# A change to a kernel

A Trainium2 kernel in raw Bass. Each change is traced through the code before it is run; then its result is given, and at the end why.

## The inputs

From the reference program:

~~~python
D_MODEL = 2048
BATCH = 1
SEQ = 256
DEPTH = 2
N_MIXERS = 2
EPS = 1e-6
CHUNK = 128
GMLP_WIDTH = D_MODEL
GMLP_GROUP = 128
GMLP_GROUPS = GMLP_WIDTH // GMLP_GROUP
HEAD_DIM = 128
HEADS_PER_GROUP = D_MODEL // 256
DILATION_CONFIGS = ((128, 1), (512, 4), (2048, 16))
N_DIL = len(DILATION_CONFIGS)
ATTN_WIDTH = HEADS_PER_GROUP * HEAD_DIM
QKV_WIDTH = 3 * N_DIL * ATTN_WIDTH
ROT_DIM = HEAD_DIM // 4
ROPE_THETA = 500000.0
FFN_DIM = 5632
CONV_WIDTH = 3
kernel_name = "hybrid_gmlp_dilated_attn_convffn"
_drawn_inputs = setup_inputs
def setup_inputs(seed: int = 0) -> dict:
    key = jax.random.key(seed)
    ks = jax.random.split(key, 24)
    n_a = (DEPTH + 1) // 2
    n_b = DEPTH // 2
    f32 = jnp.float32
    def dense(k, shape, fan_in):
        return jax.random.normal(k, shape, f32) * (fan_in ** -0.5)
    def gain(k, shape):
        return 1.0 + 0.02 * jax.random.normal(k, shape, f32)
    return {
        "x": jax.random.normal(ks[0], (BATCH, SEQ, D_MODEL), f32),
        "a_ln": gain(ks[1], (n_a, D_MODEL)),
        "a_w_in": dense(ks[2], (n_a, D_MODEL, 2 * GMLP_WIDTH), D_MODEL),
        "a_sgu_ln_g": gain(ks[3], (n_a, GMLP_WIDTH)),
        "a_sgu_ln_b": 0.02 * jax.random.normal(ks[4], (n_a, GMLP_WIDTH), f32),
        "a_w_s": dense(ks[5], (n_a, GMLP_GROUPS, CHUNK, CHUNK), CHUNK),
        "a_b_s": gain(ks[6], (n_a, GMLP_GROUPS, CHUNK)),
        "a_w_out": dense(ks[7], (n_a, GMLP_WIDTH, D_MODEL), GMLP_WIDTH),
        "b_ln": gain(ks[8], (n_b, D_MODEL)),
        "b_w_qkv": dense(ks[9], (n_b, D_MODEL, QKV_WIDTH), D_MODEL),
        "b_w_o": dense(ks[10], (n_b, ATTN_WIDTH, D_MODEL), ATTN_WIDTH),
        "ffn_ln": gain(ks[11], (DEPTH, D_MODEL)),
        "ffn_w_gate": dense(ks[12], (DEPTH, D_MODEL, FFN_DIM), D_MODEL),
        "ffn_w_up": dense(ks[13], (DEPTH, D_MODEL, FFN_DIM), D_MODEL),
        "ffn_conv_w": dense(ks[14], (DEPTH, CONV_WIDTH, FFN_DIM), CONV_WIDTH),
        "ffn_conv_b": 0.02 * jax.random.normal(ks[15], (DEPTH, FFN_DIM), f32),
        "ffn_w_down": dense(ks[16], (DEPTH, FFN_DIM, D_MODEL), FFN_DIM),
        "final_ln": gain(ks[17], (D_MODEL,)),
    }
def setup_inputs(seed=0):
    import zlib
    import numpy as np
    out = dict(_drawn_inputs(seed))
    spreads = {}
    factors = {'a_ln': 3.035,
     'a_sgu_ln_g': 7.091,
     'a_sgu_ln_b': 6.998,
     'a_b_s': 4.583,
     'b_ln': 8.0,
     'ffn_ln': 3.277,
     'ffn_conv_b': 4.669,
     'final_ln': 2.82}
    for name, (base, spread) in spreads.items():
        noise = np.random.default_rng([zlib.crc32(name.encode()), seed]).standard_normal(out[name].shape)
        drawn = base * np.exp(spread * noise) if base else spread * noise
        out[name] = __import__('jax').numpy.asarray(drawn.astype(out[name].dtype))
    for name, factor in factors.items():
        out[name] = (out[name] * factor).astype(out[name].dtype)
    return out
~~~

## The kernel

This version passes the check below. Parts that the changes do not touch are left out, as marked.

~~~python
from contextlib import ExitStack
import numpy as np
import concourse.bass as bass
from concourse import mybir
F32 = mybir.dt.float32
F32R = mybir.dt.float32r
BF16 = mybir.dt.bfloat16
ACT = mybir.ActivationFunctionType
ALU = mybir.AluOpType
AX_X = mybir.AxisListType.X
P = 128
S = 256
D = 2048
KT = D // P
FFN = 5632
FB = FFN // P
HEADS = 8
GROUPS = 3
E = 128
CHUNK = 128
EPS = 1e-6
ROT = E // 4
HALF = ROT // 2
# ... lines 24 to 26 left out
UT = 8
RING = 4
AHEAD = 2
UC = UT * P
U_V = 0
U_U = U_V + KT * KT // UT
U_AO = U_U + KT * KT // UT
# ... lines 34 to 41 stand in the diff
P_U = 0
P_AO = P_U + KT // 2
# ... lines 44 to 50 stand in the diff
X_LOADS = KT // 2
SQUARED_AT = {6: (0, 1), 7: (2,), 8: (3, 4), 9: (5,), 10: (6, 7)}
COLS = 4 * P
BLOCKS = D // COLS
BLOCK_UNITS = KT * 4 // UT
SKEW = 32
LINE = 256
LAST_UNITS = FB * 4 // UT
ENDING = RING
FIRST = 4 * KT // UT
FIRST_KT = UT // 2
# ... lines 62 to 67 left out
ADDED_QKV = 2 * (KT // 2)
ADDED_F1 = 3 * (KT // 2)
GAINS = {1: C_FLN, 2: C_BLN, 3: C_FLN + KT}
NORM_PAIRS = KT // 2
# ... lines 72 to 81 left out
SC = 2 * Q0
def by_parity(ap):
    return ap.rearrange("p (i r) -> p r i", r=2)
def parities(ap):
    return ap.rearrange("p (r i) -> p r i", r=2)
def trunk(nc, w_stream, x_t, gain_d, vecs_d, ln_row, ws_t, bs_row, mask_d, rope_d, fin_row, out):
    with ExitStack() as ctx:
        def sb(name, shape, dt=F32):
            return ctx.enter_context(nc.sbuf_tensor(name, shape, dt))
        def sem(name):
            return ctx.enter_context(nc.semaphore(name))
# ... lines 93 to 102 left out
        X = nc.alloc_sbuf_tensor_at("X", [P, KT, 2 * S], F32R, offset=x_at)
# ... lines 104 to 106 left out
        tok_std = sb("tok_std", [P, 2])
        tok_rinv = sb("tok_rinv", [P, 2])
# ... lines 109 to 115 left out
        rinv = sb("rinv", [P, S])
        std = sb("std", [P, S])
        ssum = sb("ssum", [P, 2 * S])
        sq = sb("sq", [P, 2, S])
        mean_w = sb("mean_w", [P, P])
        eps = sb("eps", [P, 1])
        hc = sb("hc", [P, 2, S])
        tsum = sb("tsum", [P, 2, S])
# ... lines 124 to 127 left out
        ident = sb("ident", [P, P])
# ... lines 129 to 133 left out
        def place(name, at, shape, dt=F32):
            assert at + int(np.prod(shape[1:])) * 4 <= arena_bytes
            return nc.alloc_sbuf_tensor_at(name, shape, dt, offset=arena_at + at)
        hid = [place("hid0", 0, [P, FB, 2 * S], F32R), place("hid1", LINE - SKEW, [P, FB, 2 * S], F32R)]
        BLK = S * 4
        V = place("V", 0, [P, 2, D])
        U = place("U", KT * BLK, [P, KT, S])
        GX = place("GX", 2 * KT * BLK, [P, KT, 2 * S], F32R)
        at = 4 * KT * BLK
# ... lines 143 to 146 left out
        ln_bias = place("ln_bias", 3 * KT * BLK + D * 4, [P, D])
        warm_r = place("warm_r", 2 * KT * BLK, [P, 2 * S], F32R)
        warm_b = place("warm_b", 2 * KT * BLK + 2 * BLK, [P, 2 * S], BF16)
        OX = place("OX", 0, [P, HEADS, 2 * S], F32R)
# ... lines 151 to 166 stand in the diff
        Z = nc.alloc_sbuf_tensor_at("Z", [P, 2, D], F32, offset=x_at)
        y_junk = nc.alloc_sbuf_tensor_at("y_junk", [P, 2, COLS], F32, offset=x_at + 2 * D * 4)
        fin_gain = nc.alloc_sbuf_tensor_at("fin_gain", [P, D], F32, offset=x_at + 3 * D * 4)
        acc = [ctx.enter_context(nc.psum_tensor(f"acc{i}", [P, 2, 2 * S], F32)) for i in range(2)]
        sc_ps = ctx.enter_context(nc.psum_tensor("sc_ps", [P, 3, 512], F32))
# ... lines 172 to 178 stand in the diff
        raw_half = sem("raw_half")
        hi_half = sem("hi_half")
# ... lines 181 to 192 left out
        units_done = sem("units_done")
# ... lines 194 to 197 left out
        hcopied = sem("hcopied")
        pair_summed = sem("pair_summed")
        half_added = sem("half_added")
        pair_taken = sem("pair_taken")
# ... lines 202 to 205 left out
        ss_clear = sem("ss_clear")
        ss_added = sem("ss_added")
        ms_ready = sem("ms_ready")
# ... lines 209 to 215 stand in the diff
        v_summed = sem("v_summed")
        v_shift_ready = sem("v_shift_ready")
# ... lines 218 to 235 left out
        swapped = sem("swapped")
        rope_sin = sem("rope_sin")
# ... lines 238 to 245 stand in the diff
        exped = sem("exped")
        rsum_inv = sem("rsum_inv")
        normed = sem("normed")
        p_turned = sem("p_turned")
        pt_ready = sem("pt_ready")
        attended = sem("attended")
        o_hi = sem("o_hi")
        o_ready = sem("o_ready")
# ... lines 254 to 268 left out
        def by_tile(ap):
            return ap.rearrange("p (a b) -> p a b", a=4)
# ... lines 271 to 277 stand in the diff
        def mixed_of(g):
            return V[:, :, P * g:P * (g + 1)]
        def mixed_pair(j):
            return V[:, :, 2 * P * j:2 * P * (j + 1)].rearrange("p n (g t) -> p g n t", g=2)
        def over(ap, n):
            return ap[:, None, :].broadcast_to([P, n, S])
        block = ctx.enter_context(nc.Block())
        @block.sync
        def _(sp):
            def load(u, q, slot):
                sp.dma_start(raw[slot][:, :], w_stream[u, :, :]).then_inc(raw_landed[slot], 16)
# ... lines 289 to 363 left out
        def _(act):
            def split_step(first, s, rounds=0):
                c = first + s + AHEAD
                slot, q = c % RING, rounds + c // RING
                act.wait_ge(raw_landed[slot], 16 * q + 16)
                wait_pos(act, units_done, RING * rounds + (c + 1 - RING))
                nc.scalar.activation(placed(w_hi, slot, c), raw[slot][:, :], ACT.Copy).then_inc(hi_ready, 1)
# ... lines 371 to 387 left out
            def rms(n):
                act.wait_ge(ms_ready, n + 1)
                act.wait_ge(cleared, 4)
                nc.scalar.activation(std[:, :], misc[:, 0:S], ACT.Sqrt, bias=eps[:, :]).then_inc(rms_ready, 1)
# ... lines 392 to 435 left out
            def ffn_evac(layer, pair, j, stage, s, done):
# ... lines 437 to 441 left out
                if stage == 1:
                    act.wait_ge(pair_taken, taken)
                    settled()
                    nc.scalar.activation(conv[:, :], gu[:, 0, 2:S + 2], ACT.Identity,
                                         bias=vecs[:, one(cv + 3 * FB + j)],
                                         scale=vecs[:, one(cv + 2 * FB + j)]).then_inc(tap2, 1)
# ... lines 448 to 454 left out
            def ffn(layer, u0, p0, ud, pd):
                if layer == 0:
                    rms(1)
                else:
                    for s in range(4, 12):
# ... lines 460 to 462 left out
                        for c, stage in DEEP_STAGES.get(s, ()):
                            if stage == 0:
                                wait_pos(act, pair_summed, p0 + c)
# ... lines 466 to 473 left out
                with act.Fori(2 * layer, FB // 2) as i:
                    for s in range(4, 12):
                        c = s // 4 - 1
                        split_step(u0, s, rounds=2 * i)
# ... lines 478 to 488 stand in the diff
                for s in range(4, BLOCKS * LAST_UNITS):
                    if U_D1 + s + AHEAD < UNITS:
                        split_step(U_D1, s)
                    if s % LAST_UNITS < 2 and s >= LAST_UNITS:
                        y_square(s // LAST_UNITS - 1, s % LAST_UNITS)
                nc.scalar.activation(tsum[:, 0, 0:1], eps[:, :], ACT.Sqrt).then_inc(rms_ready, 1)
# ... lines 495 to 499 left out
            nc.scalar.activation(std[:, 0:1], eps[:, :], ACT.Copy).then_inc(rms_ready, 1)
            act.wait_ge(gain_landed, 16)
            def x_high(kt):
                act.wait_ge(x_landed[kt // 2], 16)
                nc.scalar.activation(X[:, kt, 0:S], h[:, kt, :], ACT.Copy, scale=gain[:, kt:kt + 1]).then_inc(x_hi, 1)
            x_high(0)
            act.wait_ge(raw_half, 16)
            nc.scalar.activation(placed(w_hi, 0, 0, 0, UC // 2), raw[0][:, 0:UC // 2], ACT.Copy).then_inc(hi_half, 1)
            x_high(1)
            act.wait_ge(raw_landed[0], 16)
            nc.scalar.activation(placed(w_hi, 0, 0, UC // 2, UC), raw[0][:, UC // 2:UC], ACT.Copy).then_inc(hi_ready, 1)
# ... lines 511 to 514 left out
            for s in range(X_LOADS - AHEAD, BLOCKS * BLOCK_UNITS + 4):
                split_step(U_V, s)
                for i in SQUARED_AT.get(s, ()):
                    wait_pos(act, ss_added, i - 1)
# ... lines 519 to 525 stand in the diff
                    v_evac(0, 0)
                    v_evac(0, 1)
# ... lines 528 to 532 left out
            for k in range(4, KT * KT // UT + 4):
# ... lines 534 to 543 left out
                for jg in range(NORM_PAIRS):
                    if k == gx_step(jg):
                        act.wait_ge(gated, jg + 1)
                        act.wait_ge(v_normed, 2 * BLOCKS)
                        nc.scalar.activation(GX[:, pair_of(jg), 0:S], U[:, pair_of(jg), :], ACT.Copy).then_inc(gx_hi, 1)
# ... lines 549 to 552 left out
            with act.Fori(1, KT // 4) as i:
                for s in range(4, 12):
                    c = s // 4 - 1
                    split_step(U_AO, s, rounds=2 * i)
# ... lines 557 to 570 stand in the diff
                    wait_pos(act, roped, gi)
                    nc.scalar.activation(swap[0:HALF, :, :], QK[par][2 * HALF:3 * HALF, m, :, :], ACT.Copy)\
# ... lines 573 to 583 stand in the diff
                    nc.scalar.activation(sm[:, a:b], sm[:, a:b], ACT.Exp, bias=nmax[:, t:t + 1],
                                         accum_out=rsum[:, t:t + 1]).then_inc(exped, 1)
# ... lines 586 to 627 stand in the diff
                    c = s // 2 - 1
                    split_step(U_WO, s, rounds=i)
                    if s % 2:
                        residual(3, P_WO + 2 * i + c, 2 * i + c)
# ... lines 632 to 636 left out
        def _(dve):
            def split_step(first, s, rounds=0):
                c = first + s + AHEAD
                slot = c % RING
                dve.wait_ge(hi_ready, RING * rounds + c + 1)
                nc.vector.tensor_tensor(placed(w_lo, slot, c), raw[slot][:, :], placed(w_hi, slot, c), ALU.subtract)\
                    .then_inc(lo_ready, 1)
            def sum_pair(pair, s, added):
                dve.wait_ge(hcopied, pair + 1 - added)
                nc.vector.tensor_tensor(tsum[:, :, :], hc[:, :, :], acc[s][:, :, S:2 * S], ALU.add)\
                    .then_inc(pair_summed, 1)
            def inverse_rms(n):
                dve.wait_ge(rms_ready, n + 2)
                to, source = rinv[:, :], std[:, :]
                if n == 2:
                    to, source = parities(to), by_parity(source)
                nc.vector.reciprocal(to, source).then_inc(rinv_ready, 1)
                dve.wait_ge(rinv_ready, n + 1)
# ... lines 655 to 698 left out
            def ffn(layer, u0, p0, ud, pd):
# ... lines 700 to 708 left out
                with dve.Fori(layer, FB // 2) as i:
                    for s in range(4, 12):
                        c = s // 4 - 1
                        split_step(u0, s, rounds=2 * i)
# ... lines 713 to 724 stand in the diff
                if c < BLOCKS - 1 or t:
                    dve.wait_ge(units_done, U_D1 + LAST_UNITS * (c + 1))
                else:
                    dve.wait_ge(first_half_done, 1)
                dve.wait_ge(h_turned, NORM_PAIRS)
                nc.vector.tensor_tensor(turned_h(t, c), by_tile(acc[c % 2][:, t, :]), turned_h(t, c), ALU.add)\
                    .then_inc(y_added, 1)
            def y_gain(c, t):
                dve.wait_ge(fin_landed, 16)
                dve.wait_ge(y_added, 2 * c + t + 1)
                nc.vector.tensor_tensor(by_tile(Z[:, t, COLS * c:COLS * (c + 1)]), turned_h(t, c),
                                        by_tile(fin_gain[:, COLS * c:COLS * (c + 1)]), ALU.mult).then_inc(y_gained, 1)
            def y_out(t):
                dve.wait_ge(fin_rms[t], 1)
                nc.vector.reciprocal(fin_rinv[:, t:t + 1], fin_std[:, t:t + 1]).then_inc(fin_rinv_ready[t], 1)
# ... lines 740 to 854 left out
            with dve.Fori(1, KT // 4) as i:
                for s in range(4, 12):
                    c = s // 4 - 1
                    split_step(U_AO, s, rounds=2 * i)
                    if s % 4 == 0:
# ... lines 860 to 876 stand in the diff
                    dve.wait_ge(swapped, 2 * gi + 2)
                    nc.vector.tensor_tensor(swap[0:rows, :, :], swap[0:rows, :, :],
                                            rope[0:rows, 1, None, :].broadcast_to([rows, 2, S]), ALU.mult)\
                        .then_inc(rope_sin, 1)
                    nc.vector.tensor_tensor(QK[par][0:rows, m, :, :], QK[par][0:rows, m, :, :],
                                            rope[0:rows, 0, None, :].broadcast_to([rows, 2, S]), ALU.mult)\
                        .then_inc(rope_cos, 1)
                    dve.wait_ge(rope_sin, gi + 1)
                    dve.wait_ge(rope_cos, gi + 1)
                    nc.vector.tensor_tensor(QK[par][0:rows, m, :, :], QK[par][0:rows, m, :, :], swap[0:rows, :, :],
                                            ALU.add).then_inc(roped, 1)
            def mask_scores(h_):
                dve.wait_ge(mask_landed, 16)
                dve.wait_ge(scored, h_ + 1)
                for a, b, c in score_parts:
                    nc.vector.scalar_tensor_tensor(sm[:, a:b], sc_flat[:, c:c + b - a], float(E) ** -0.5, mask[:, a:b],
                                                   ALU.mult, ALU.add).then_inc(masked, 1)
                for t, (a, b, _) in enumerate(score_parts):
                    dve.wait_ge(masked, 2 * h_ + t + 1)
                    nc.vector.reduce_max(nmax[:, t:t + 1], sm[:, a:b], AX_X, negate=True).then_inc(maxed, 1)
            def normalize(h_):
                dve.wait_ge(exped, 2 * h_ + 2)
                nc.vector.reciprocal(rrec[:, :], rsum[:, :]).then_inc(rsum_inv, 1)
                dve.wait_ge(rsum_inv, h_ + 1)
                for t, (a, b, _) in enumerate(score_parts):
                    nc.vector.tensor_scalar(sm[:, a:b], sm[:, a:b], rrec[:, t:t + 1], None, ALU.mult)\
# ... lines 903 to 934 stand in the diff
                for s in range(2, 6):
                    c = s // 2 - 1
                    if s % 2 == 0:
                        residual(3, P_WO + 2 * i + c, 2 * i + c, c, U_WO + 4 * i + 2 * (c + 1))
# ... lines 939 to 946 left out
        def _(pe):
            def multiply(u, slot, tiles, needs=None):
                pe.wait_ge(lo_ready, u + 1)
                for n, (bank, moving, kt, first, last) in enumerate(tiles):
                    if needs:
                        needs(kt)
                    hi = w_hi[slot][:, n * P:(n + 1) * P]
                    lo = w_lo[slot][:, n * P:(n + 1) * P]
                    nc.tensor.matmul(bank, hi, moving[:, kt, :], start=first, stop=False)
                    op = nc.tensor.matmul(bank[:, S:2 * S], lo, moving[:, kt, 0:S], start=False, stop=last)
                op.then_inc(units_done, 1)
            def tiles_of(pair_set, moving, k_tiles, n):
                at = [n * UT + t for t in range(UT)]
                return [(acc[pair_set][:, a // k_tiles, :], moving, a % k_tiles, a % k_tiles == 0,
                         a % k_tiles == k_tiles - 1) for a in at]
            def token_unit(u, slot, pair_set, moving, k0, k_tiles, needs=None, half=None):
                if half is None:
                    pe.wait_ge(lo_ready, u + 1)
                for j in range(2):
                    if half is not None:
                        pe.wait_ge((lo_half, lo_ready)[j], 1)
                    kt = k0 + j
                    if needs:
                        needs(kt)
                    hi, lo = (placed(w, slot, u, COLS * j, COLS * (j + 1)) for w in (w_hi, w_lo))
                    for t in range(2):
                        bank = acc[pair_set][:, t, :]
                        xh, xl = moving[:, kt, P * t:P * (t + 1)], moving[:, kt, S + P * t:S + P * (t + 1)]
                        nc.tensor.matmul(bank, xh, hi, start=(kt == 0), stop=False)
                        nc.tensor.matmul(bank, xl, hi, start=False, stop=False)
                        op = nc.tensor.matmul(bank, xh, lo, start=False, stop=(kt == k_tiles - 1))
                op.then_inc(units_done, 1)
            def two_pairs(u, pair, moving, k_tiles, needs=None, after=None):
                per = 2 * k_tiles // UT
                for n in range(2 * per):
                    if n % per == 0:
                        wait_pos(pe, pair_summed, pair + n // per - 1)
# ... lines 984 to 987 left out
            def mean_square(n):
                pe.wait_ge(ss_added, NORM_PAIRS * (n + 1))
                for b in range(2):
# ... lines 991 to 996 stand in the diff
                for k in range(FIRST):
                    p, at = k % 2, k // 2 * FIRST_KT
                    if k < 2:
                        wait_pos(pe, pair_summed, pair + p - 1)
# ... lines 1001 to 1022 left out
            def last_down():
# ... lines 1024 to 1036 left out
                for t in range(2):
                    for n in range(LAST_UNITS - ENDING, LAST_UNITS):
# ... lines 1039 to 1041 left out
                        for j in range(2):
                            kt = 2 * n + j
# ... lines 1044 to 1053 left out
            def down(layer, ud, pd):
                with pe.Fori(0, 2) as i:
                    pe.wait_ge(hid_ready, FB * (layer + 1))
                    for c in range(4):
                        wait_pos(pe, pair_summed, pd + 4 * i + c - 1)
                        for n in range(11):
                            def needs(kt, c=c, n=n):
# ... lines 1061 to 1068 left out
            for u in range(BLOCKS * BLOCK_UNITS):
                c = u // BLOCK_UNITS
                if c > 1 and u % BLOCK_UNITS == 0:
                    pe.wait_ge(v_gelued, 2 * (c - 1))
# ... lines 1073 to 1084 stand in the diff
                        pe.wait_ge(v_gelued, 6 + k // 2)
                    wait_pos(pe, pair_summed, P_U + k // 4 - 1)
                multiply(U_U + k, k % RING, tiles_of(k // 4 % 2, X, KT, k % 4))
# ... lines 1088 to 1096 left out
            def gx_needed(kt):
                if kt % 2 == 0:
                    pe.wait_ge(gx_ready, kt // 2 + 1)
# ... lines 1100 to 1122 stand in the diff
                for a, b, c in score_parts:
                    for n in range((b - a) // P):
# ... lines 1125 to 1170 stand in the diff
                for t, (bank, moving, kt, first, last_tile) in zip(kts, out_tiles(n, kts)):
                    hi, lo = w_hi[n][:, t * P:(t + 1) * P], w_lo[n][:, t * P:(t + 1) * P]
# ... lines 1173 to 1190 stand in the diff
            multiply(U_WO + 3, 3, out_tiles(3, range(HEADS)))
            with pe.Fori(1, KT // 4) as i:
                two_pairs(U_WO + 4 * i, P_WO + 2 * i, OX, HEADS)
            product(U_F1, P_F1, FB, X, KT, normed_ready(3), 3, deep=True, turn=h_turn)
            last_down()
def blocks(w):
    k, n = w.shape
    return w.reshape(k // P, P, n // P, P).transpose(2, 0, 1, 3)
def head_order():
    first, second, rest = list(range(HALF)), list(range(HALF, ROT)), list(range(ROT, E))
    return first + rest[:HALF] + second + rest[HALF:]
def by_depth(w):
    first = w[:4].reshape(2, 2, KT // FIRST_KT, FIRST_KT, P, P).transpose(2, 0, 3, 1, 4, 5)
    return np.concatenate([first.reshape(4, KT, P, P), w[4:]])
def by_tokens(w):
    return w.reshape(w.shape[0] // 4, 4, w.shape[1], P, P).transpose(0, 2, 1, 3, 4)
def stream(a_w_in, a_w_out, b_w_qkv, b_w_o, gate, up, down):
    w_in = blocks(a_w_in)
# ... lines 1209 to 1217 stand in the diff
    return v.reshape(-1, P).T
def rope_table():
    inv = np.float32(THETA) ** (-np.arange(0, ROT, 2, dtype=np.float32) / np.float32(ROT))
    ang = (np.arange(S, dtype=np.float32)[:, None] * inv[None, :].astype(np.float32)).T
# ... lines 1222 to 1262 left out
~~~

## The check

Each version is built for the chip and then run in the instruction-level simulator with its race detector on. The run must end, and the outputs must be finite and agree with the reference within bounds. A version can fail by a data race, a semaphore race, a deadlock, NaN or inf, wrong values, a read of memory that it has not written, or a refusal by the build. The simulator fills memory that was never written with NaN and refuses most reads of bytes that still belong to an earlier tile.

## Change 1, to the kernel above

~~~diff
--- before.py
+++ after.py
@@ -34,8 +34,13 @@
 U_F0 = U_AO + KT * KT // UT
 U_D0 = U_F0 + 2 * FB * KT // UT
 U_QKV = U_D0 + KT * FB // UT
-HEAD_UNITS = 3 * GROUPS * KT // UT
-U_WO = U_QKV + HEADS * HEAD_UNITS
+V_TILES = 4
+V_BLOCKS = HEADS * GROUPS // V_TILES
+V_UNITS = V_TILES * KT // UT
+HEAD_UNITS = 2 * GROUPS * KT // UT
+U_HEADS = U_QKV + (V_BLOCKS - 1) * V_UNITS
+U_VLAST = U_HEADS + HEADS * HEAD_UNITS
+U_WO = U_VLAST + V_UNITS
 U_F1 = U_WO + KT * HEADS // UT
 U_D1 = U_F1 + 2 * FB * KT // UT
 UNITS = U_D1 + KT * FB // UT
@@ -44,7 +49,7 @@
 P_F0 = P_AO + KT // 2
 P_D0 = P_F0 + FB
 P_QKV = P_D0 + KT // 2
-HEAD_PAIRS = 5
+HEAD_PAIRS = GROUPS
 P_WO = P_QKV + HEADS * HEAD_PAIRS
 P_F1 = P_WO + KT // 2
 P_D1 = P_F1 + FB
@@ -151,16 +156,15 @@
         at = HEADS * 2 * BLK
         QK = [place(f"QK{i}", at + i * 6 * BLK, [P, GROUPS, 2, S]) for i in range(2)]
         at += 12 * BLK
-        VT = [place(f"VT{i}", at + i * 3 * BLK, [P, GROUPS, 2, P]) for i in range(2)]
-        at += 6 * BLK
-        vrow = place("vrow", at, [P, GROUPS, S])
-        swap = place("swap", at + 3 * BLK, [P, 2, S])
-        rope = place("rope", at + 5 * BLK, [P, 2, S])
-        at += 7 * BLK
+        VA = place("VA", at, [P, 2, HEADS * GROUPS * E])
+        at += 2 * HEADS * GROUPS * E * 4
+        swap = place("swap", at, [P, 2, S])
+        rope = place("rope", at + 2 * BLK, [P, 2, S])
+        at += 4 * BLK
         sm = place("sm", at, [P, SC])
-        pt = place("pt", at + SC * 4, [P, SC])
-        mask = place("mask", at + 2 * SC * 4, [P, SC])
-        at += 3 * SC * 4
+        pt = [place(f"pt{i}", at + (1 + i) * SC * 4, [P, SC]) for i in range(2)]
+        mask = place("mask", at + 3 * SC * 4, [P, SC])
+        at += 4 * SC * 4
         nmax = place("nmax", at, [P, 2])
         rsum = place("rsum", at + 32, [P, 2])
         rrec = place("rrec", at + 64, [P, 2])
@@ -172,7 +176,7 @@
         sc_flat = sc_ps[:, :, :].rearrange("p b c -> p (b c)")
         misc = ctx.enter_context(nc.psum_tensor("misc", [P, 512], F32))
         mix_ps = [sc_ps[:, 2, 0:S], misc[:, 0:S]]
-        out_ps = sc_ps[:, 0, 0:S]
+        out_ps = [sc_ps[:, 2, 0:S], misc[:, 0:S]]
         score_parts = ((0, Q0, 0), (Q0, SC, Q0))
         turned = [sc_ps[:, 0, :], sc_ps[:, 1, :], sc_ps[:, 2, :], misc[:, :]]
         raw_landed = [sem(f"raw_landed{i}") for i in range(RING)]
@@ -209,7 +213,6 @@
         rms_ready = sem("rms_ready")
         rinv_ready = sem("rinv_ready")
         gelued = sem("gelued")
-        tok_ms = sem("tok_ms")
         tok_rms = sem("tok_rms")
         tok_rinv_ready = sem("tok_rinv_ready")
         v_gelued = sem("v_gelued")
@@ -238,8 +241,7 @@
         rope_cos = sem("rope_cos")
         roped = sem("roped")
         swap_clear = sem("swap_clear")
-        vh_turned = sem("vh_turned")
-        vh_ready = sem("vh_ready")
+        va_ready = [sem(f"va_ready{t}") for t in range(2)]
         scored = sem("scored")
         masked = sem("masked")
         maxed = sem("maxed")
@@ -271,7 +273,7 @@
         def vec(c):
             return vecs[:, c:c + 1]
         def placed(tiles, slot, u, a=0, b=UC):
-            at = SKEW // 4 if u < U_U else 0
+            at = SKEW // 4 if u < U_U or U_QKV <= u < U_HEADS or U_VLAST <= u < U_WO else 0
             return tiles[slot][:, at + a:at + b]
         def by_chunk(ap):
             return ap.rearrange("p g (n t) -> p g n t", n=2)
@@ -478,11 +480,11 @@
                         ffn_evac(layer, p0 + 2 * i + c, 2 * i + c, s % 4, c, u0 + 8 * i + 4 * (c + 1))
                 def down(i, s):
                     c = s // 11 - 1
-                    split_step(ud, s, rounds=11 * i)
+                    split_step(ud + 44 * i, s)
                     if c >= 0 and s % 11 == 0:
                         residual(2, pd + 4 * i + c, 4 * i + c)
                 if layer == 0:
-                    with act.Fori(0, 2) as i:
+                    for i in range(2):
                         for s in range(4, 48):
                             down(i, s)
             def last_down():
@@ -519,7 +521,6 @@
                     nc.scalar.activation((tsum, hc)[i % 2][:, :, :], h[:, pair_of(i), :], ACT.Square)\
                         .then_inc(x_squared, 1)
                 if s == BLOCK_UNITS + 5:
-                    act.wait_ge(tok_ms, 1)
                     rms(0)
                     nc.scalar.activation(tok_std[:, :], misc[:, S:S + 2], ACT.Sqrt, bias=eps[:, :]).then_inc(tok_rms, 1)
                 if s == BLOCK_UNITS + 6:
@@ -557,14 +558,18 @@
                     if s % 4 == 0:
                         residual(1, P_AO + 2 * i + c, 2 * i + c)
             ffn(0, U_F0, P_F0, U_D0, P_D0)
-            def evac(h_, m, stage, par):
-                pair = P_QKV + HEAD_PAIRS * h_ + m
+            def va_evac(b, done):
+                act.wait_ge(units_done, done)
+                act.wait_ge(tok_rinv_ready, 2)
+                nc.scalar.activation(VA[:, 0, COLS * b:COLS * (b + 1)], acc[b % 2][:, 0, :], ACT.Copy,
+                                     scale=tok_rinv[:, 0:1]).then_inc(va_ready[0], 1)
+            def evac(h_, m, stage):
+                pair, par = P_QKV + HEAD_PAIRS * h_ + m, h_ % 2
                 if stage == 0:
-                    act.wait_ge(units_done, U_QKV + HEAD_UNITS * h_ + (4 * (m + 1) if m < 4 else HEAD_UNITS))
+                    act.wait_ge(units_done, U_HEADS + HEAD_UNITS * h_ + 4 * (m + 1))
                     act.wait_ge(pair_summed, pair)
-                    n = 2 if m < 4 else 1
-                    nc.scalar.activation(hc[:, 0:n, :], acc[(par + m) % 2][:, 0:n, 0:S], ACT.Copy).then_inc(hcopied, 1)
-                if stage == 1 and m < GROUPS:
+                    nc.scalar.activation(hc[:, :, :], acc[(pair - P_QKV + 1) % 2][:, :, 0:S], ACT.Copy).then_inc(hcopied, 1)
+                if stage == 1:
                     gi = GROUPS * h_ + m
                     act.wait_ge(pair_taken, pair + 1 - ADDED_QKV)
                     act.wait_ge(swap_clear, 1)
@@ -573,11 +578,6 @@
                         .then_inc(swapped, 1)
                     nc.scalar.activation(swap[2 * HALF:3 * HALF, :, :], QK[par][0:HALF, m, :, :], ACT.Copy)\
                         .then_inc(swapped, 1)
-            def v_turn(h_, part, par):
-                act.wait_ge(vh_turned, 2 * h_ + part + 1)
-                a, b = ((0, 2), (2, 3))[part]
-                nc.scalar.activation(VT[par][:, a:b, :, :].rearrange("p g a b -> p (g a b)"),
-                                     misc[:, 0:S * (b - a)], ACT.Copy).then_inc(vh_ready, 1)
             def softmax_exp(h_):
                 for t, (a, b, _) in enumerate(score_parts):
                     act.wait_ge(maxed, 2 * h_ + t + 1)
@@ -586,42 +586,46 @@
             def p_turn(h_):
                 act.wait_ge(p_turned, h_ + 1)
                 for a, b, c in score_parts:
-                    nc.scalar.activation(pt[:, a:b], sc_flat[:, c:c + b - a], ACT.Copy).then_inc(pt_ready, 1)
+                    nc.scalar.activation(pt[h_ % 2][:, a:b], sc_flat[:, c:c + b - a], ACT.Copy).then_inc(pt_ready, 1)
             def head_out(h_):
                 act.wait_ge(attended, h_ + 1)
                 settled()
-                nc.scalar.activation(by_parity(OX[:, h_, 0:S]), parities(out_ps), ACT.Copy).then_inc(o_hi, 1)
-            def head_step(h_, par, t, before, rounds=0, c0=0):
-                split_step(U_QKV + c0, t, rounds=rounds)
-                if before:
-                    if t < 1:
-                        evac(h_ - 1, 4, 0, 1 - par)
-                        v_turn(h_ - 1, 0, 1 - par)
-                    if t == 2:
-                        v_turn(h_ - 1, 1, 1 - par)
-                        p_turn(h_ - 1)
-                    if t == 6:
-                        head_out(h_ - 1)
-                if t >= 4:
-                    evac(h_, t // 4 - 1, t % 4, par)
-                if t == 16:
-                    softmax_exp(h_)
-            rms(2)
-            for t in range(4, HEAD_UNITS):
-                head_step(0, 0, t, False)
-            with act.Fori(0, 3) as i:
-                for k in range(2):
-                    for t in range(HEAD_UNITS):
-                        head_step(2 * i + 1 + k, 1 - k, t, True, rounds=9 * i, c0=HEAD_UNITS * (1 + k))
+                nc.scalar.activation(by_parity(OX[:, h_, 0:S]), parities(out_ps[h_ % 2]), ACT.Copy).then_inc(o_hi, 1)
+            def head_step(h_, t):
+                last = h_ - 1
+                if last >= 0:
+                    if t in (0, 1):
+                        evac(last, GROUPS - 1, t)
+                    if t == 0 and 0 < last < HEADS - 1:
+                        head_out(last - 1)
+                    if t == 4:
+                        softmax_exp(last)
+                    if t == 8:
+                        p_turn(last)
+                if h_ < HEADS and t >= 4 and t % 4 < 2:
+                    evac(h_, t // 4 - 1, t % 4)
+            for s in range(4, (V_BLOCKS - 1) * V_UNITS):
+                split_step(U_QKV, s)
+                if s == 6:
+                    rms(2)
+                    nc.scalar.activation(tok_std[:, :], misc[:, S:S + 2], ACT.Sqrt, bias=eps[:, :]).then_inc(tok_rms, 1)
+                if s >= V_UNITS and s % V_UNITS == 0:
+                    va_evac(s // V_UNITS - 1, U_QKV + s)
+            for h_ in range(HEADS):
+                for t in range(HEAD_UNITS):
+                    split_step(U_HEADS + HEAD_UNITS * h_, t)
+                    if h_ == 0 and t == 0:
+                        va_evac(V_BLOCKS - 2, U_HEADS)
+                    head_step(h_, t)
+            for t in range(V_UNITS):
+                split_step(U_VLAST, t)
+                head_step(HEADS, t)
             last = HEADS - 1
-            for t in range(HEAD_UNITS):
-                head_step(last, 1, t, True, c0=HEAD_UNITS * last)
+            va_evac(V_BLOCKS - 1, U_WO)
+            p_turn(last)
             split_step(U_WO, 0)
-            evac(last, 4, 0, 1)
-            v_turn(last, 0, 1)
+            head_out(last - 1)
             split_step(U_WO, 1)
-            p_turn(last)
-            v_turn(last, 1, 1)
             head_out(last)
             with act.Fori(0, 4) as i:
                 for s in range(2, 6):
@@ -713,12 +717,12 @@
                         ffn_evac(layer, p0 + 2 * i + c, 2 * i + c, s % 4, c)
                 def down(i, s):
                     c = s // 11 - 1
-                    split_step(ud, s, rounds=11 * i)
+                    split_step(ud + 44 * i, s)
                     if c >= 0 and s % 11 == 0:
                         residual(2, pd + 4 * i + c, 4 * i + c, c % 2, ud + 44 * i + 11 * (c + 1))
                         x_low(2, 4 * i + c)
                 if layer == 0:
-                    with dve.Fori(0, 2) as i:
+                    for i in range(2):
                         for s in range(4, 48):
                             down(i, s)
             def y_add(c, t):
@@ -860,17 +864,20 @@
                         residual(1, P_AO + 2 * i + c, 2 * i + c, c, U_AO + 8 * i + 4 * (c + 1))
                         x_low(1, 2 * i + c)
             ffn(0, U_F0, P_F0, U_D0, P_D0)
-            def evac(h_, m, stage, par):
-                pair = P_QKV + HEAD_PAIRS * h_ + m
+            def va_evac(b, done):
+                dve.wait_ge(units_done, done)
+                nc.vector.tensor_scalar(VA[:, 1, COLS * b:COLS * (b + 1)], acc[b % 2][:, 1, :], tok_rinv[:, 1:2], None,
+                                        ALU.mult).then_inc(va_ready[1], 1)
+            def evac(h_, m, stage):
+                pair, par = P_QKV + HEAD_PAIRS * h_ + m, h_ % 2
                 if stage == 0:
-                    n = 2 if m < 4 else 1
                     dve.wait_ge(hcopied, pair + 1 - ADDED_QKV)
-                    nc.vector.tensor_tensor(tsum[:, 0:n, :], hc[:, 0:n, :], acc[(par + m) % 2][:, 0:n, S:2 * S], ALU.add)\
+                    nc.vector.tensor_tensor(tsum[:, :, :], hc[:, :, :], acc[(pair - P_QKV + 1) % 2][:, :, S:2 * S], ALU.add)\
                         .then_inc(pair_summed, 1)
                     dve.wait_ge(pair_summed, pair + 1)
-                    to = QK[par][:, m, :, :] if m < GROUPS else vrow[:, 2 * (m - 3):2 * (m - 3) + n, :]
-                    nc.vector.tensor_tensor(to, tsum[:, 0:n, :], over(rinv, n), ALU.mult).then_inc(pair_taken, 1)
-                if stage == 1 and m < GROUPS:
+                    nc.vector.tensor_tensor(QK[par][:, m, :, :], tsum[:, :, :], over(rinv, 2), ALU.mult)\
+                        .then_inc(pair_taken, 1)
+                if stage == 1:
                     gi = GROUPS * h_ + m
                     rows = 3 * HALF
                     dve.wait_ge(rope_landed, 16)
@@ -903,32 +910,43 @@
                         .then_inc(normed, 1)
             def head_out(h_):
                 dve.wait_ge(o_hi, h_ + 1)
-                nc.vector.tensor_tensor(by_parity(OX[:, h_, S:2 * S]), parities(out_ps), by_parity(OX[:, h_, 0:S]),
+                nc.vector.tensor_tensor(by_parity(OX[:, h_, S:2 * S]), parities(out_ps[h_ % 2]), by_parity(OX[:, h_, 0:S]),
                                         ALU.subtract).then_inc(o_ready, 1)
-            def head_step(h_, par, t, before, rounds=0, c0=0):
-                split_step(U_QKV + c0, t, rounds=rounds)
-                if before and t == 0:
-                    evac(h_ - 1, 4, 0, 1 - par)
-                if before and t == 6:
-                    head_out(h_ - 1)
-                if t >= 4:
-                    evac(h_, t // 4 - 1, t % 4, par)
-                if t == 15:
-                    mask_scores(h_)
-                if t == 17:
-                    normalize(h_)
-            inverse_rms(2)
-            for t in range(4, HEAD_UNITS):
-                head_step(0, 0, t, False)
-            with dve.Fori(0, 3) as i:
-                for k in range(2):
-                    for t in range(HEAD_UNITS):
-                        head_step(2 * i + 1 + k, 1 - k, t, True, rounds=9 * i, c0=HEAD_UNITS * (1 + k))
+            def head_step(h_, t):
+                last = h_ - 1
+                if last >= 0:
+                    if t in (0, 1):
+                        evac(last, GROUPS - 1, t)
+                    if t == 0 and 0 < last < HEADS - 1:
+                        head_out(last - 1)
+                    if t == 3:
+                        mask_scores(last)
+                    if t == 5:
+                        normalize(last)
+                if h_ < HEADS and t >= 4 and t % 4 < 2:
+                    evac(h_, t // 4 - 1, t % 4)
+            for s in range(4, (V_BLOCKS - 1) * V_UNITS):
+                split_step(U_QKV, s)
+                if s == 6:
+                    inverse_rms(2)
+                    dve.wait_ge(tok_rms, 2)
+                    nc.vector.reciprocal(tok_rinv[:, :], tok_std[:, :]).then_inc(tok_rinv_ready, 1)
+                    dve.wait_ge(tok_rinv_ready, 2)
+                if s >= V_UNITS and s % V_UNITS == 0:
+                    va_evac(s // V_UNITS - 1, U_QKV + s)
+            for h_ in range(HEADS):
+                for t in range(HEAD_UNITS):
+                    split_step(U_HEADS + HEAD_UNITS * h_, t)
+                    if h_ == 0 and t == 0:
+                        va_evac(V_BLOCKS - 2, U_HEADS)
+                    head_step(h_, t)
+            for t in range(V_UNITS):
+                split_step(U_VLAST, t)
+                head_step(HEADS, t)
             last = HEADS - 1
-            for t in range(HEAD_UNITS):
-                head_step(last, 1, t, True, c0=HEAD_UNITS * last)
+            va_evac(V_BLOCKS - 1, U_WO)
             split_step(U_WO, 0)
-            evac(last, 4, 0, 1)
+            head_out(last - 1)
             split_step(U_WO, 1)
             head_out(last)
             with dve.Fori(0, 4) as i:
@@ -991,6 +1009,11 @@
                     op = nc.tensor.matmul(misc[:, 0:S], mean_w[:, :], ssum[:, b * S:(b + 1) * S],
                                           start=(b == 0), stop=(b == 1))
                 op.then_inc(ms_ready, 1)
+            def token_mean_square(n, part):
+                pe.wait_ge(ss_added, NORM_PAIRS * (n + 1))
+                for t in range(2):
+                    for b in range(2):
+                        nc.tensor.matmul(misc[:, S + t:S + t + 1], part(b, t), mean_w[:, 0:1], start=(b == 0), stop=(b == 1))
             def normed_ready(n):
                 return lambda kt: pe.wait_ge(x_ready, KT * n + kt + 1)
             def pairs_by_depth(u, pair, moving, needs, n=None, ms_at=5):
@@ -1073,12 +1096,8 @@
                 token_unit(U_V + u, u % RING, c % 2, X, 2 * (u % BLOCK_UNITS), KT, normed_ready(0) if c == 0 else None,
                            True if u == 0 else None)
                 if u == BLOCK_UNITS + 4:
+                    token_mean_square(0, lambda b, t: ssum[:, S * b + P * t:S * b + P * (t + 1)])
                     mean_square(0)
-                    for t in range(2):
-                        for b in range(2):
-                            op = nc.tensor.matmul(misc[:, S + t:S + t + 1], ssum[:, S * b + P * t:S * b + P * (t + 1)],
-                                                  mean_w[:, 0:1], start=(b == 0), stop=(b == 1))
-                    op.then_inc(tok_ms, 1)
             for k in range(KT * KT // UT):
                 if k % 4 == 0:
                     if k < 8:
@@ -1100,23 +1119,14 @@
             product(U_AO, P_AO, KT // 2, GX, KT, gx_needed, deep=True)
             product(U_F0, P_F0, FB, X, KT, normed_ready(1), 1)
             down(0, U_D0, P_D0)
-            def v_turn(h_, part):
-                pe.wait_ge(pair_taken, P_QKV - ADDED_QKV + HEAD_PAIRS * h_ + 4 + part)
-                if part:
-                    pe.wait_ge(vh_ready, 2 * h_ + 1)
-                a, b = ((0, 2), (2, 3))[part]
-                for n in range(2 * (b - a)):
-                    op = nc.tensor.transpose(misc[:, P * n:P * (n + 1)],
-                                             vrow[:, a + n // 2, P * (n % 2):P * (n % 2 + 1)], ident[:, :])
-                op.then_inc(vh_turned, 1)
-            def scores(h_, par):
+            def scores(h_):
                 pe.wait_ge(roped, GROUPS * (h_ + 1))
                 for g in range(GROUPS):
                     for t in range(2):
-                        q = QK[par][:, g, 0, P * t:P * (t + 1)]
+                        q = QK[h_ % 2][:, g, 0, P * t:P * (t + 1)]
                         a, b = (0, S) if g == 0 else (P * t, P * (t + 1))
                         c = Q0 * t + (S + P * (g - 1) if g else 0)
-                        op = nc.tensor.matmul(sc_flat[:, c:c + b - a], q, QK[par][:, g, 1, a:b], start=True, stop=True)
+                        op = nc.tensor.matmul(sc_flat[:, c:c + b - a], q, QK[h_ % 2][:, g, 1, a:b], start=True, stop=True)
                 op.then_inc(scored, 1)
             def p_turn(h_):
                 pe.wait_ge(normed, 2 * h_ + 2)
@@ -1125,46 +1135,62 @@
                         op = nc.tensor.transpose(sc_flat[:, c + P * n:c + P * (n + 1)], sm[:, a + P * n:a + P * (n + 1)],
                                                  ident[:, :])
                 op.then_inc(p_turned, 1)
-            def attend(h_, par):
+            def attend(h_):
                 pe.wait_ge(pt_ready, 2 * h_ + 2)
-                pe.wait_ge(vh_ready, 2 * (h_ + 1))
-                both = pt[:, :].rearrange("p (t c) -> p t c", t=2)
+                for t in range(2):
+                    pe.wait_ge(va_ready[t], (GROUPS * h_ + GROUPS - 1) // V_TILES + 1)
+                def v(g, t):
+                    return VA[:, t, E * (GROUPS * h_ + g):E * (GROUPS * h_ + g + 1)]
+                both = pt[h_ % 2][:, :].rearrange("p (t c) -> p t c", t=2)
                 for n in range(2):
-                    nc.tensor.matmul(out_ps, VT[par][:, 0, n, :], both[:, :, P * n:P * (n + 1)], start=(n == 0), stop=False)
+                    nc.tensor.matmul(out_ps[h_ % 2], v(0, n), both[:, :, P * n:P * (n + 1)], start=(n == 0), stop=False)
                 for t in range(2):
                     for g in range(1, GROUPS):
-                        op = nc.tensor.matmul(out_ps[:, P * t:P * (t + 1)], VT[par][:, g, t, :],
+                        op = nc.tensor.matmul(out_ps[h_ % 2][:, P * t:P * (t + 1)], v(g, t),
                                               both[:, t, S + P * (g - 1):S + P * g], start=False,
                                               stop=(t == 1 and g == GROUPS - 1))
                 op.then_inc(attended, 1)
-            def head(h_, par, before, u, needs=None, first=False):
+            def of_last(h_, t):
+                if h_ >= 0:
+                    if t == 2:
+                        scores(h_)
+                    if t == 6:
+                        p_turn(h_)
+                    if t == 9 and h_ < HEADS - 2:
+                        attend(h_)
+            def v_block(b, u0, needs=None):
+                for n in range(V_UNITS):
+                    u = u0 + n
+                    token_unit(u, u % RING, b % 2, X, 2 * n, KT, needs)
+                    if b == 0 and n == 5:
+                        token_mean_square(2, lambda b, t: by_parity(ssum[:, S * b:S * (b + 1)])[:, t, :])
+                        mean_square(2)
+                    if b == V_BLOCKS - 1:
+                        of_last(HEADS - 1, n)
+            for b in range(V_BLOCKS - 1):
+                if b < 2:
+                    pe.wait_ge(pair_summed, P_QKV - 1 + b)
+                else:
+                    for t in range(2):
+                        pe.wait_ge(va_ready[t], b - 1)
+                v_block(b, U_QKV + V_UNITS * b, normed_ready(2) if b == 0 else None)
+            for h_ in range(HEADS):
                 for t in range(HEAD_UNITS):
-                    m, b = t // 4, t % 4 // 2
+                    m = t // 4
+                    pair = HEAD_PAIRS * h_ + m
                     if t % 4 == 0:
-                        pe.wait_ge(pair_summed, P_QKV + HEAD_PAIRS * h_ + m - 1)
-                    kts = [(t % 2) * UT + n for n in range(UT)]
-                    slot = (t + (0 if par == 0 else HEAD_UNITS)) % RING
-                    multiply(u + t, slot, [(acc[(par + m) % 2][:, b, :], X, kt, kt == 0, kt == KT - 1) for kt in kts],
-                             needs if t < 2 else None)
-                    if first and t == 3:
-                        mean_square(2)
-                    if before:
-                        if t == 0:
-                            p_turn(h_ - 1)
-                        if t == 1:
-                            v_turn(h_ - 1, 1)
-                        if t == 3:
-                            attend(h_ - 1, 1 - par)
-                    if t == 14:
-                        scores(h_, par)
-                    if t == HEAD_UNITS - 1:
-                        v_turn(h_, 0)
-            head(0, 0, False, U_QKV, normed_ready(2), first=True)
-            with pe.Fori(0, 3) as i:
-                for k in range(2):
-                    head(2 * i + 1 + k, 1 - k, True, U_QKV + HEAD_UNITS * (1 + k) + 2 * HEAD_UNITS * i)
+                        if pair < 2:
+                            for n in range(2):
+                                pe.wait_ge(va_ready[n], V_BLOCKS - 2 + pair)
+                        else:
+                            pe.wait_ge(pair_summed, P_QKV + pair - 1)
+                    u = U_HEADS + HEAD_UNITS * h_ + t
+                    multiply(u, u % RING, [(acc[(pair + 1) % 2][:, t % 4 // 2, :], X, kt, kt == 0, kt == KT - 1)
+                                           for kt in range(t % 2 * UT, t % 2 * UT + UT)])
+                    of_last(h_ - 1, t)
+            pe.wait_ge(pair_summed, P_WO - 1)
+            v_block(V_BLOCKS - 1, U_VLAST)
             last = HEADS - 1
-            head(last, 1, True, U_QKV + HEAD_UNITS * last)
             def out_tiles(n, kts):
                 return [(acc[n // 2][:, n % 2, :], OX, kt, kt == 0, kt == HEADS - 1) for kt in kts]
             def out_part(n, kts):
@@ -1173,18 +1199,19 @@
                     nc.tensor.matmul(bank, hi, moving[:, kt, :], start=first, stop=False)
                     op = nc.tensor.matmul(bank[:, S:2 * S], lo, moving[:, kt, 0:S], start=False, stop=last_tile)
                 return op
-            early = range(HEADS - 1)
+            early = range(HEADS - 2)
             pe.wait_ge(lo_ready, U_WO + 1)
-            pe.wait_ge(pair_summed, P_WO - 1)
+            pe.wait_ge(pair_summed, P_WO)
             out_part(0, early)
-            p_turn(last)
+            attend(last - 1)
             pe.wait_ge(lo_ready, U_WO + 2)
             out_part(1, early)
-            v_turn(last, 1)
+            attend(last)
             pe.wait_ge(lo_ready, U_WO + 3)
-            pe.wait_ge(pair_summed, P_WO)
             out_part(2, early)
-            attend(last, 1)
+            pe.wait_ge(o_ready, HEADS - 1)
+            for n in range(3):
+                out_part(n, [HEADS - 2])
             pe.wait_ge(o_ready, HEADS)
             for n in range(3):
                 out_part(n, [HEADS - 1]).then_inc(units_done, 1)
@@ -1209,9 +1236,9 @@
     ffn = [np.stack([blocks(g), blocks(u)], 1) for g, u in zip(gate, up)]
     qkv = b_w_qkv.reshape(D, 3, GROUPS, HEADS, E).transpose(3, 2, 1, 0, 4)
     qk = qkv[:, :, 0:2][..., np.array(head_order())].reshape(HEADS, 2 * GROUPS, D, E)
-    qkv = np.concatenate([qk, qkv[:, :, 2]], 1)
+    v = by_tokens(qkv[:, :, 2].reshape(HEADS * GROUPS, KT, P, E))
     parts = [by_tokens(w_in[KT:]), w_in[:KT], by_depth(blocks(a_w_out)), ffn[0], blocks(down[0]),
-             qkv.reshape(-1, P, E), blocks(b_w_o), by_depth(ffn[1].reshape(-1, KT, P, P)), by_tokens(blocks(down[1]))]
+             v[:-1], qk.reshape(-1, P, E), v[-1:], blocks(b_w_o), by_depth(ffn[1].reshape(-1, KT, P, P)), by_tokens(blocks(down[1]))]
     tiles = np.concatenate([p.reshape(-1, P, P) for p in parts])
     return np.ascontiguousarray(tiles.reshape(UNITS, UT, P, P).transpose(0, 2, 1, 3)).reshape(UNITS, P, UC)
 def columns(v):
~~~

### Trace

1. The diff in order.
 - Unit constants: V_TILES, V_BLOCKS, V_UNITS, U_HEADS and U_VLAST are new. HEAD_UNITS goes 18→12 and HEAD_PAIRS 5→3.
 - Arena: VT and vrow go, VA comes, `pt` is doubled, and swap, rope, sm and mask move.
 - PSUM: `out_ps` becomes sc bank 2 / misc by head parity.
 - Semaphores: `tok_ms`, `vh_turned`, `vh_ready` go; `va_ready[2]` comes.
 - `placed` skews the V units too.
 - ACT and DVE: `down` is unrolled; `va_evac`, `evac`, `head_step` and the tail are rewritten.
 - PE: `token_mean_square`, `v_block`, `of_last`, the head loop and the tail are rewritten. Host: weight order.

2. Numbers. U_D0=272, U_QKV=272+88=360, V_BLOCKS=6, V_UNITS=8, U_HEADS=400, U_VLAST=400+96=496, U_WO=504. The old sum 360+144 is also 504, so UNITS is unchanged. P_QKV=68, P_WO=92; the old P_WO was 108. Both are even, so the pair-to-acc parity after WO holds.

3. Space. BLK=1024. QK ends at 28672, VA (24576 B) at 53248, swap and rope at 57344. With SC=1024 (Q0=512, the bank size that `sc_flat` implies), four 4096 B tiles end at 73728, plus under 100 B. hid1 already needs 224+90112 B in the same arena, so `place` accepts it.

4. Are units split under the same skew with which they are read? `placed(..., c)` ignores `rounds`, so the old down loop would give c=ud+s+2 in both trips. Unrolled, `split_step(ud + 44 * i, s)` covers 278..321 and 322..365, so 360..365 are skewed. The V loop s=4..39 covers 366..401, with 400 and 401 unskewed. Heads cover 402..497, with 496 and 497 skewed. VLAST covers 498..505, and 504 and 505 are plain. `token_unit` reads through `placed` with the real u, while `multiply` and `out_part` read offset 0. They match, and the +32 B width was already used for u<U_U. 44 is a multiple of 4, so slots agree.

5. Host order. The transpose gives (HEADS, GROUPS, 3, D, E). `v` has tile 3h+g, four tiles per block, kt-major inside, and two kt per unit. VA columns 512b+128j therefore hold tile 4b+j, which `E * (GROUPS * h_ + g)` reads. The qk part has 6 times 16 tiles per head = 12 units; PE uses pair m=t//4, bank t%4//2, kt half t%2. Agrees.

6. Norms. `by_parity(ssum...)[:, t, :]` picks tokens 2i+t, the order which `parities(rinv)` from `by_parity(std)` gives for n=2. So VA rows get the right scale. Each token group in misc closes before the next start clears bits, and `mean_square` comes last with `ms_ready`. The Trainium skill's page on TensorE says matmuls start and complete in program order, so `ms_ready` covers the token columns and the ssum reads. That replaces `tok_ms`. Counts: tok_rms reaches 2; `tok_rinv_ready` 2 presumes one increment in the first phase, whose line is left out.

7. Could ACT's `rms(2)` at s==6 hang? PE issues the mean after unit 365; its lo copy comes from down i=1, s=47, before the V loop. x_ready and ss_added come from the down residuals. No cycle.

8. V blocks in acc. b=0 waits pair_summed 67 (pair 66 in acc[0]), b=1 waits 68. b=2 waits va_ready 1, b=4 waits 3: the evacuation of b-2 each time. ACT reads bank 0 and DVE bank 1 of a set, distinct banks. `va_evac(0)` at s=8 waits 368; ACT's split of unit 370 needs only 367. `va_evac(4)` sits at head 0, t=0 with 400. VA overwrites old hid bytes, but units_done 368 is past all of down.

9. Head pairs. Pair 0 goes to acc[1] and waits va_ready 4 (block 3); pair 1 to acc[0] waits 5 (block 4). Pair 2 waits pair_summed 69, pair 0 summed. Evac reads `acc[(pair - P_QKV + 1) % 2]`, the same set. Pair 23 is in acc[0], pair 22 in acc[1]; block 5 uses acc[1] and waits 91, which is pair 22. WO part 0 waits 92, which is pair 23. Part 2 in acc[1] follows `attend(last)`, which waits va_ready (21+2)//4+1=6. All closed.

10. One middle head, U its first unit. DVE t=0 sums the last pair, t=1 ropes it; PE t=2 scores; DVE t=3 masks; ACT t=4 exps before its evac; DVE t=5 normalizes; PE t=6 turns; ACT t=8 copies pt; PE t=9 attends. ACT t=4 splits U+6 needing units_done U+3, ACT t=8 needs U+7, and PE t=9 needs lo of U+9, split at t=7. Each wait looks to an earlier step. `attend(5)` needs va_ready 5, present; `attend(6)` needs 6 and is deferred by `h_ < HEADS - 2`.

11. Is the score PSUM free when `scores(h)` writes banks 0 and 1? For h≤6 `attend(h-1)` waited pt_ready. For h=7 that attend has not run. `scores(7)` waits roped 24; that DVE add waited swapped 48 from ACT's evac at head_step(8,1), behind ACT's `p_turn(6)` on its strict FIFO queue. Queue order alone is not offered as a completion claim: ACT's `evac(7,2,*)` copies carry completion increments, and the reads drain ahead in that one in-order pipe. The same kind of chain lets the tail read OX on lo_ready. Closed, though it is thinner than a direct wait.

12. Double buffers. `p_turn(h)` writes pt[h%2] after ACT's `head_out(h-2)` waited attended h-1; for h=7 that is `head_out(5)` at head 7, t=0. `attend(h)` writes out_ps[h%2], and `head_out(h-2)` lies on DVE before normalize(h). QK[h%2] is rewritten at t=4 after `mask_scores(h-1)` waited on scored. sm is rewritten only after scored h+1, issued behind PE's `p_turn(h-1)`. misc is next written by attend(1), after va_ready, which follows ACT's misc reads.

13. Tail. ACT: va_evac(5) on 504, p_turn(7), split 506 (needs 503), head_out(6), split 507 (needs 504), head_out(7). PE: lo 505, part 0 with heads 0..5, attend(6), lo 506 (unit 505, VLAST t=7), part 1, attend(7), lo 507 (unit 506, before DVE's head_out(6)), part 2, o_ready 7, head 6, o_ready 8, head 7. No cycle. Heads 0..5 are covered: `head_out(5)` precedes the DVE split of 504. The three open sums sit in three banks, and attends use other banks.

14. Counters and operands. Each head pair gives one hcopied, pair_summed and pair_taken, so ADDED_QKV and ADDED_F1 stay valid. ACT Copy with a [P,1] scale is already used by x_high; DVE takes one PSUM input; VA and pt are both F32. The loads of rope and mask and the clearing of swap are in left-out lines; their new bytes are still hid bytes, as the old ones were.

15. No fault stands. The riskiest new access is `scores(7)` over the banks that ACT's `p_turn(6)` reads, closed by `pe.wait_ge(roped, GROUPS * (h_ + 1))` through swapped. The forecast is a pass, with some doubt for the unseen lines.

Verdict before the run: it passes the check (chance of passing: 82 in 100).

### Result

The version passed the check.

## Why change 1 passed

A near version failed with a data race:

~~~text
RaceCondition: Single-core race (core 0)
WRITE(ssum) without proper synchronization with prior op READ(ssum) which is PE instruction #5757, but this WRITE is only synchronized with PE instructions through #5756.
Prior Instruction I-7558 :  PE Matmult out=[dt.float32@misc_set+256:[[512, 128], [1, 1]]] in=[dt.float32@mean_w_set:[[128, 128], [1, 1]], dt.float32@ssum_set:[[512, 128], [2, 128]]] start_tensor_calc=True stop_tensor_calc=False tile_size=(128, 128) tile_position=(0, 0) 
Current Instruction I-238 :  PL Memset wait:S[ms_ready]>=3 out=[dt.float32@ssum_set:[[512, 128], [1, 512]]] mode=Const constant=0  update:S[ss_clear]++1
~~~

From that version to this one (the hunks that bear on the fault; 11 others are left out):

~~~diff
--- before.py
+++ after.py
@@ -214,5 +214,4 @@
         rinv_ready = sem("rinv_ready")
         gelued = sem("gelued")
-        tok_ms = sem("tok_ms")
         tok_rms = sem("tok_rms")
         tok_rinv_ready = sem("tok_rinv_ready")
@@ -523,5 +522,4 @@
                         .then_inc(x_squared, 1)
                 if s == BLOCK_UNITS + 5:
-                    act.wait_ge(tok_ms, 1)
                     rms(0)
                     nc.scalar.activation(tok_std[:, :], misc[:, S:S + 2], ACT.Sqrt, bias=eps[:, :]).then_inc(tok_rms, 1)
@@ -610,5 +608,4 @@
                 split_step(U_QKV, s)
                 if s == 6:
-                    act.wait_ge(tok_ms, 2)
                     rms(2)
                     nc.scalar.activation(tok_std[:, :], misc[:, S:S + 2], ACT.Sqrt, bias=eps[:, :]).then_inc(tok_rms, 1)
@@ -1011,9 +1010,9 @@
                                           start=(b == 0), stop=(b == 1))
                 op.then_inc(ms_ready, 1)
-            def token_mean_square(part):
+            def token_mean_square(n, part):
+                pe.wait_ge(ss_added, NORM_PAIRS * (n + 1))
                 for t in range(2):
                     for b in range(2):
-                        op = nc.tensor.matmul(misc[:, S + t:S + t + 1], part(b, t), mean_w[:, 0:1], start=(b == 0), stop=(b == 1))
-                op.then_inc(tok_ms, 1)
+                        nc.tensor.matmul(misc[:, S + t:S + t + 1], part(b, t), mean_w[:, 0:1], start=(b == 0), stop=(b == 1))
             def normed_ready(n):
                 return lambda kt: pe.wait_ge(x_ready, KT * n + kt + 1)
@@ -1098,6 +1097,6 @@
                            True if u == 0 else None)
                 if u == BLOCK_UNITS + 4:
+                    token_mean_square(0, lambda b, t: ssum[:, S * b + P * t:S * b + P * (t + 1)])
                     mean_square(0)
-                    token_mean_square(lambda b, t: ssum[:, S * b + P * t:S * b + P * (t + 1)])
             for k in range(KT * KT // UT):
                 if k % 4 == 0:
@@ -1165,6 +1164,6 @@
                     token_unit(u, u % RING, b % 2, X, 2 * n, KT, needs)
                     if b == 0 and n == 5:
+                        token_mean_square(2, lambda b, t: by_parity(ssum[:, S * b:S * (b + 1)])[:, t, :])
                         mean_square(2)
-                        token_mean_square(lambda b, t: by_parity(ssum[:, S * b:S * (b + 1)])[:, t, :])
                     if b == V_BLOCKS - 1:
                         of_last(HEADS - 1, n)
~~~

The place most easily broken is the new token matmuls' read of `ssum`. Pool's Memset clears `ssum` after waiting on `ms_ready`, and that semaphore is raised only by the last matmul of `mean_square`.

The near version issued `mean_square(2)` first and `token_mean_square` after it. The message shows the result. The Memset with `S[ms_ready]>=3` is ordered only through PE #5756, likely the last matmul of `mean_square(2)`. PE #5757 still reads `ssum` with step 2, which is the `by_parity` operand, and writes `misc_set+256`. The near version's `tok_ms` increment came after those reads, but this Memset waits only on `ms_ready`.

Here `token_mean_square(2, ...)` stands before `mean_square(2)`. It has its own `pe.wait_ge(ss_added, NORM_PAIRS * (n + 1))`, so it reads finished sums. The deciding rule is in the Trainium skill's page on TensorE: matmuls start and complete in program order. The `ms_ready` increment therefore covers the token reads of `ssum` and the token columns in `misc`. That also makes the removed `tok_ms` waits unnecessary, because `rms` waits on `ms_ready` before the activation that writes `tok_std` reads `misc[:, S:S + 2]`.

The kernel before the change also had token matmuls behind `mean_square(0)`. The Pool lines that protected `ssum` there are left out. The near version on a chip: not run.

The trace in hindsight. The forecast was right. Step 6 decided it: it put `mean_square` last and said `ms_ready` "covers the token columns and the ssum reads", which is exactly the order that the near version lacked. It did not name the Pool clear of `ssum`, whose lines are left out.



The `tok_rinv_ready` count in step 6 and the rope, mask and swap preparation in step 14 rested on left-out lines; the pass settles them for the simulator. It also settles step 11's doubt about `scores(7)` after `p_turn(6)` there. The message's "through #5756" agrees with a checker that counts PE's instructions by position.

To carry over. When matmuls are added beside a group whose last matmul releases a buffer, check that every new read of that buffer is issued before the matmul carrying the increment on which the overwriting engine waits.
